# Two transformer blocks: hybrid attention, gated convolution, routed experts, feed-forward layers

A Trainium2 kernel in Tile, and a series of changes to it. Each change is traced through the code, then its result is given.

The kernel runs two layers of convolution, window and global attention and sixteen routed experts, then a second block of feed-forward, mixing and feed-forward, over 512 tokens of width 1024. Weights stream through `issue`, `take` and `rel`: the SP queue loads them into slots of tag `w` in `wp` (and `wx` during the experts), `self.cap` bounds how many are outstanding, and `take_hl` splits a weight into `hi` and `lo` tiles so that `mm3` can multiply in three passes. TensorE accumulates in PSUM tiles from `psa` (one bank each) and `psb` (two banks each); VectorE and ScalarE evacuate them, and together with GpSimd they normalise and combine. Semaphores are generated from the dependencies between tiles, and a tile takes a slot at its first write once the slot's previous tile has had all its accesses.

## The inputs

The reference program's inputs, by name, type and shape:

~~~text
x: float32 [1, 512, 1024]
c: float32 [1, 1024]
ctx: float32 [1, 256, 1024]
c_ctx: float32 [1024]
ada_w: float32 [2, 1024, 6144]
ada_b: float32 [2, 6144]
norm1_g: float32 [2, 1024]
norm2_g: float32 [2, 1024]
w_in: float32 [2, 1024, 2304]
conv_a_w: float32 [2, 3, 256]
conv_b_w: float32 [2, 31, 256]
conv_b_b: float32 [2, 256]
conv_ln_g: float32 [2, 256]
conv_ln_b: float32 [2, 256]
sink: float32 [2, 4]
q_norm_g: float32 [2, 64]
k_norm_g: float32 [2, 64]
w_out: float32 [2, 1024, 1024]
router_w: float32 [2, 1024, 16]
w_gate: float32 [2, 16, 1024, 1024]
w_up: float32 [2, 16, 1024, 1024]
w_down: float32 [2, 16, 1024, 1024]
final_g: float32 [1024]
positions_2: int32 [1, 512]
ffn1_norm_2: float32 [1, 1024]
ffn1_w_gate_2: float32 [1, 1024, 2816]
ffn1_w_up_2: float32 [1, 1024, 2816]
ffn1_w_down_2: float32 [1, 2816, 1024]
mix_norm_2: float32 [1, 1024]
w_in_2: float32 [1, 1024, 4000]
mla_q_norm_2: float32 [1, 256]
mla_w_uq_2: float32 [1, 256, 768]
mla_kv_norm_2: float32 [1, 128]
mla_w_ukv_2: float32 [1, 128, 1024]
diff_lam_q1_2: float32 [1, 64]
diff_lam_k1_2: float32 [1, 64]
diff_lam_q2_2: float32 [1, 64]
diff_lam_k2_2: float32 [1, 64]
diff_subln_2: float32 [1, 128]
w_proj_mla_2: float32 [1, 512, 1024]
w_proj_diff_2: float32 [1, 512, 1024]
w_out_2: float32 [1, 1024, 1024]
ffn2_norm_2: float32 [1, 1024]
ffn2_w_gate_2: float32 [1, 1024, 2816]
ffn2_w_up_2: float32 [1, 1024, 2816]
ffn2_w_down_2: float32 [1, 2816, 1024]
final_norm_2: float32 [1024]
~~~

## The kernel

This version passes the check below. Parts that the changes do not touch are left out, as marked.

~~~python
from contextlib import ExitStack
import concourse.bass as bass
import concourse.tile as tile
from concourse import mybir
F32 = mybir.dt.float32
F32R = mybir.dt.float32r
BF = mybir.dt.bfloat16
I32 = mybir.dt.int32
U32 = mybir.dt.uint32
AF = mybir.ActivationFunctionType
ALU = mybir.AluOpType
AX = mybir.AxisListType
PSUM = bass.MemoryType.PSUM
DRAM = bass.MemoryType.DRAM
D = 1024
S = 512
C = 256
NX = 4
NC = 2
EPS = 1e-6
NW = 6
NW2 = 7
NEG = -1.0e30
TWO_PI = 6.283185307179586
LAM_INIT = 0.8 - 0.6
PI_PARTS = (6.28125, 0.0019350051879882812, 3.0199159819e-07)
PV = {}
_n = 0
# ... lines 29 to 35 left out
NPV = _n
CT = {}
_n = 0
for _name, _w in (
    ("ident", 128), ("mgt", 128), ("mlt", 128), ("cos", 256), ("sin", 256),
    ("half", 1), ("quar", 1), ("invf", 24),
):
    CT[_name] = (_n, _w)
    _n += _w
NCT = _n
RV = {}
# ... lines 47 to 50 left out
NRV = _n
def MARK(_):
    pass
class Kern:
    def __init__(self, tc, ctx, a):
        self.tc, self.nc, self.a = tc, tc.nc, a
        nc = self.nc
        self.const = ctx.enter_context(tc.tile_pool(name="const", bufs=1))
        self.xy = ctx.enter_context(tc.tile_pool(name="xy", bufs=2))
        self.wp = ctx.enter_context(tc.tile_pool(name="wp", bufs=NW))
        self.smp = ctx.enter_context(tc.tile_pool(name="smp", bufs=3))
        self.wx = None
        self.psa = ctx.enter_context(tc.tile_pool(name="psa", bufs=4, space=PSUM))
        self.psb = ctx.enter_context(tc.tile_pool(name="psb", bufs=2, space=PSUM))
        self.dram = ctx.enter_context(tc.tile_pool(name="dram", bufs=1, space=DRAM))
        self.n = 0
        self.ring = []
        self.entries = []
        self.nissued = 0
# ... lines 70 to 73 left out
        self.load_consts()
    def nm(self, s):
        self.n += 1
        return f"{s}{self.n}"
    def phase(self, **pools):
        es = ExitStack()
        for name, bufs in pools.items():
            setattr(self, name, es.enter_context(self.tc.tile_pool(name=self.nm(name), bufs=bufs)))
        return es
    def w8(self, shape, dt=F32, s="w", pool=None):
        return (pool or self.wp).tile([128] + list(shape), dt, name=self.nm(s), tag="w")
    def one(self, pool, shape, dt=F32, s="o", bufs=None):
        return pool.tile([128] + list(shape), dt, name=self.nm(s), tag=s, bufs=bufs)
    def t2(self, shape=(512,), dt=F32, s="t"):
        return self.t2p.tile([128] + list(shape), dt, name=self.nm(s), tag="t2")
    def p3(self, shape=(768,), dt=F32, s="p"):
        return self.p3p.tile([128] + list(shape), dt, name=self.nm(s), tag="p3")
    def sm(self, w, tag, dt=F32, bufs=None):
        return self.smp.tile([128, w], dt, name=self.nm(tag), tag=tag, bufs=bufs)
    def pa(self, shape=(512,)):
        return self.psa.tile([128] + list(shape), F32, name=self.nm("pa"), tag="pa")
    def pb(self, shape=(1024,)):
        return self.psb.tile([128] + list(shape), F32, name=self.nm("pb"), tag="pb")
    def load_consts(self):
        nc, a, const = self.nc, self.a, self.const
        self.pv = const.tile([128, NPV], F32, name="pv")
        nc.scalar.dma_start(out=self.pv, in_=a["pv"])
        self.ct = const.tile([128, NCT], F32, name="ct")
        nc.scalar.dma_start(out=self.ct, in_=a["cst"])
        self.rv = const.tile([128, NRV], F32, name="rv")
        nc.gpsimd.dma_start(out=self.rv, in_=a["rowv"].to_broadcast([128, NRV]))
        self.ident = self.ctv("ident")
        self.identb = const.tile([128, 128], BF, name="identb")
        nc.vector.tensor_copy(self.identb, self.ident)
        self.mgt = const.tile([128, 128], BF, name="mgtb")
        nc.vector.tensor_copy(self.mgt, self.ctv("mgt"))
        self.mlt = const.tile([128, 128], BF, name="mltb")
        nc.vector.tensor_copy(self.mlt, self.ctv("mlt"))
        self.junk = const.tile([128, 1024], BF, name="junk")
    def pvv(self, name, i0=0, n=None):
        o, w = PV[name]
        n = w - i0 if n is None else n
        return self.pv[:, o + i0:o + i0 + n]
    def ctv(self, name):
        o, w = CT[name]
        return self.ct[:, o:o + w]
    def rvv(self, name, i0=0, n=None):
        o, w = RV[name]
        n = w - i0 if n is None else n
        return self.rv[:, o + i0:o + i0 + n]
    def issue(self):
        shape, ap, kind = self.entries[self.nissued]
        pool = self.wp
        if kind == "x" and self.wx is not None and (self.nissued - self.w0) % (NW + NW2) >= NW:
            pool = self.wx
        t = self.w8(shape, pool=pool)
        self.nc.sync.dma_start(out=t, in_=ap)
        self.ring.append(t)
        self.nissued += 1
    def pump(self):
        while self.nissued < len(self.entries) and self.nissued - self.nfree < self.cap:
            if self.cap > NW and self.entries[self.nissued][2] != "x":
                break
            self.issue()
    def take(self):
        if not self.ring:
            self.issue()
        self.ntaken += 1
        return self.ring.pop(0)
    def rel(self, n):
        self.nfree += n
        self.pump()
    def take_hl(self, pool=None):
        nc = self.nc
        w = self.take()
        shape = list(w.shape[1:])
        hi = self.w8(shape, F32R, "wh", pool)
        lo = self.w8(shape, F32R, "wl", pool)
        nc.scalar.copy(hi, w)
        nc.gpsimd.tensor_tensor(lo, w, hi.bitcast(F32), op=ALU.subtract)
        self.rel(1)
        return hi, lo
# ... lines 156 to 167 left out
    def rms_scale(self, src, nt):
        nc = self.nc
        ss = self.sm(nt, f"ss{nt}")
        for t in range(nt):
            nc.scalar.activation(out=self.junk, in_=src(t), func=AF.Square, accum_out=ss[:, t:t + 1])
        v = self.sm(nt, f"v{nt}")
        nc.vector.tensor_scalar(v, ss, 1.0 / D, EPS, op0=ALU.mult, op1=ALU.add)
        return self.rsqrt(v, nt)
    def split(self, src, hi, lo, eng=None):
        nc = self.nc
        nc.scalar.copy(hi, src)
        (eng or nc.gpsimd).tensor_tensor(lo, src, hi.bitcast(F32), op=ALU.subtract)
    def evac(self, out, in_):
        self.evn += 1
        if self.evn % 2:
            self.nc.scalar.copy(out, in_)
        else:
            self.nc.vector.tensor_copy(out, in_)
    def mm3(self, ps, l, r, first, last):
        nc = self.nc
        nc.tensor.matmul(ps, lhsT=l[0], rhs=r[0], start=first, stop=False)
        nc.tensor.matmul(ps, lhsT=l[0], rhs=r[1], start=False, stop=False)
        nc.tensor.matmul(ps, lhsT=l[1], rhs=r[0], start=False, stop=last)
    def norm_T(self, xs, nt, acol, bcol, hi, lo):
        nc = self.nc
        n = nt * 128
        for k in range(8):
            ps = self.pa()
            for t in range(nt):
                nc.tensor.transpose(ps[:, t * 128:(t + 1) * 128], xs(t)[:, k * 128:(k + 1) * 128], self.ident)
            f = self.t2((n,))
            if bcol is None:
                nc.vector.tensor_scalar(f, ps[:, :n], acol(k), None, op0=ALU.mult)
            else:
                nc.vector.tensor_scalar(f, ps[:, :n], acol(k), bcol(k), op0=ALU.mult, op1=ALU.add)
            self.split(f, hi(k), lo(k))
    def mods_round(self, l, r):
        MARK("mods_round")
        nc = self.nc
        ps = self.pa()
        for k in range(8):
            w = self.take()
            for g in range(4):
                nc.tensor.matmul(ps[32 * g:32 * g + 32, :], lhsT=self.sT[:, k, :], rhs=w[:, g * 512:(g + 1) * 512],
                                 start=(k == 0), stop=(k == 7))
            self.rel(1)
        md = self.t2()
        nc.scalar.copy(md, ps)
        pt = self.pa((4, 4, 32))
        for j in range(4):
            nc.tensor.transpose(pt[:, j].rearrange("p g m -> p (g m)"), md[:, j * 128:(j + 1) * 128], self.ident)
        for m in range(2):
            nc.vector.tensor_tensor(
                self.mods[l][:, m, r * 16:(r + 1) * 16].rearrange("p (g j) -> p g j", g=4),
                pt[:, :, :, m].rearrange("p j g -> p g j"),
                self.pvv("adab", l * 48 + r * 16, 16).rearrange("p (g j) -> p g j", g=4),
                op=ALU.add)
    def mod(self, l, m, i):
        return self.mods[l][:, m, i * 8:(i + 1) * 8]
    def affine(self, l, m, which):
        a = self.const.tile([128, 8], F32, name=self.nm("aff"))
        self.nc.vector.scalar_tensor_tensor(a, self.mod(l, m, 3 * which + 1), 1.0,
                                            self.pvv("n2" if which else "n1", l * 8, 8),
                                            op0=ALU.add, op1=ALU.mult)
        return a
    def row_bcast(self, vec, out, halves=None):
        nc = self.nc
        for h in range(2):
            ps = self.pa()
            for j in range(4):
                k = 4 * h + j
                nc.tensor.matmul(ps[:, j * 128:(j + 1) * 128], lhsT=vec[:, k:k + 1].to_broadcast([128, 128]),
                                 rhs=self.ident, start=True, stop=True)
            self.evac(out[:, h * 512:(h + 1) * 512], ps)
    def dense_entries(self, name, l, n0, n1, shape):
        for i in range(n0, n1):
            src = self.a[name][l, i] if l is not None else self.a[name][i]
            if len(shape) == 2:
                src = src.rearrange("p (a b) -> p a b", a=shape[0])
            self.entries.append((list(shape), src, "d"))
    def ada_entries(self, l, r):
        for k in range(8):
            self.entries.append(([2048], self.a["ada_w"][l * D + k * 128:l * D + (k + 1) * 128, r * 2048:(r + 1) * 2048], "a"))
    def expert_entries(self, l):
        for e in range(16):
            for nm in ("w_gate", "w_up", "w_down"):
                for q in range(4):
                    r0 = (l * 16 + e) * D + q * 256
                    self.entries.append(([2, 1024], self.a[nm][r0:r0 + 256, :].rearrange("(k p) f -> p k f", p=128), "x"))
# ... lines 257 to 269 left out
        def ffn(i):
            for f0, nf in ((0, 6), (6, 5)):
                for p in range(f0, f0 + nf):
                    self.dense_entries(f"f{i}g", None, p, p + 1, (8, 256))
                    self.dense_entries(f"f{i}u", None, p, p + 1, (8, 256))
                for h in range(2):
                    for q in range(3):
                        n = 4 if f0 == 0 or q < 2 else 2
                        r = (2 * f0 + 4 * q) * 128
                        self.entries.append(([n, 512], self.a[f"f{i}d"][r:r + n * 128, h * 512:(h + 1) * 512]
                                             .rearrange("(k p) f -> p k f", p=128), "d"))
# ... lines 281 to 291 left out
    def load_x(self, src, srcc):
        nc = self.nc
        if src is not None:
            self.x = [self.xy.tile([128, 2, 1024], F32, name=self.nm("x"), tag="xy") for _ in range(2)]
            for t in range(4):
                nc.scalar.dma_start(out=self.xt(t), in_=src[t * 128:(t + 1) * 128, :])
        if srcc is not None:
            self.xc = self.xy.tile([128, 2, 1024], F32, name=self.nm("xc"), tag="xyc", bufs=1)
            for t in range(2):
                nc.scalar.dma_start(out=self.ct_(t), in_=srcc[t * 128:(t + 1) * 128, :])
    def xt(self, t):
        return self.x[t // 2][:, t % 2]
    def ct_(self, t):
        return self.xc[:, t]
    def first_block(self):
        nc, a = self.nc, self.a
        self.load_x(a["x"], a["ctx"])
        self.sT = self.const.tile([128, 8, 32], F32, name="sT")
        nc.gpsimd.memset(self.sT, 0.0)
        nc.scalar.activation(out=self.sT[:, :, 0:2], in_=self.pvv("c").rearrange("p (k m) -> p k m", m=2), func=AF.Silu)
        self.mods = [self.const.tile([128, 2, 48], F32, name=f"mods{l}") for l in range(2)]
        self.pump()
        self.rope_angles()
        es = self.phase(t2p=4)
        self.mods_round(0, 0)
        es.close()
        for l in range(2):
            self.layer(l)
    def layer(self, l):
        nc = self.nc
        last = l == 1
        T = [(0, NX, self.xt), (1, NC, self.ct_)]
        es = self.phase(t2p=8, p3p=3)
        ea = self.phase(att=1)
        eh = self.phase(hp=1)
        MARK("norm")
        hT = []
        for m, nt, src in T:
            A = self.affine(l, m, 0)
            B = self.mod(l, m, 0)
# ... lines 332 to 340 left out
        yT = [self.xy.tile([128, 4, 512], F32, name=self.nm("y"), tag="xy") for _ in range(2)]
        y = [lambda k: yT[k // 4][:, k % 4]]
        if not last:
            ycT = self.xy.tile([128, 8, 256], F32, name=self.nm("yc"), tag="xyc", bufs=1)
            y.append(lambda k: ycT[:, k])
        kq = self.qkv_group(l, hT, last)
        ep = self.phase(ptp=2)
        self.attn_window(l, kq, y[0])
        self.attn_global(l, kq, y[0])
# ... lines 350 to 359 left out
        T = T[:1] if last else T
        eo = self.phase(yo=1, wo=4)
        self.out_proj(l, y, T)
        eo.close()
        es.close()
        self.moe(l, T)
    def conv_group(self, l, hT, y, last):
        MARK("conv_group")
        nc = self.nc
        sets = [(0, 512)] if last else [(0, 512), (1, 256)]
        hb = self.sm(62, "hb")
        nc.vector.tensor_scalar(hb, self.pvv("cwb", l * 62, 62), 0.5, None, op0=ALU.mult)
        def two(w, m, n):
            out = []
            for q in range(2):
                pp = self.pa()
                for k in range(8):
                    self.mm3(pp[:, :n], [t[:, k, q * 128:(q + 1) * 128] for t in w],
                             [h(k) for h in hT[m]], k == 0, k == 7)
                out.append(pp)
            return out
        for ch in range(2):
            w = self.take_hl()
            for m, n in sets:
                pv, pg = two(w, m, n)
                th = self.t2((n,))
                nc.scalar.activation(out=th, in_=pg[:, :n], func=AF.Tanh, scale=0.5)
                u = self.p3((n + 30,), s="u")
                nc.gpsimd.memset(u[:, 0:15], 0.0)
                nc.gpsimd.memset(u[:, n + 15:], 0.0)
                nc.vector.scalar_tensor_tensor(u[:, 15:15 + n], th, 1.0, pv[:, :n], op0=ALU.add, op1=ALU.mult)
                ac = y[m](2 + ch)
                nc.vector.tensor_scalar(ac, u[:, 0:n], hb[:, ch * 31:ch * 31 + 1], self.pvv("cbb", l * 2 + ch, 1),
                                        op0=ALU.mult, op1=ALU.add)
# ... lines 394 to 396 left out
        for ch in range(2):
            w = self.take_hl()
            for m, n in sets:
                pc, ph = two(w, m, n)
                ac = self.t2((n,))
                nc.scalar.copy(ac, pc[:, :n])
                u = self.p3((n + 2,), s="u")
                nc.gpsimd.memset(u[:, 0:1], 0.0)
                nc.gpsimd.memset(u[:, n + 1:], 0.0)
                nc.vector.tensor_tensor(u[:, 1:1 + n], ac, ph[:, :n], op=ALU.mult)
                cv = y[m](ch)
                wa = lambda j: self.pvv("cwa", l * 6 + ch * 3 + j, 1)
                nc.vector.tensor_scalar(cv, u[:, 0:n], wa(0), None, op0=ALU.mult)
                for j in (1, 2):
                    nc.vector.scalar_tensor_tensor(cv, u[:, j:j + n], wa(j), cv, op0=ALU.mult, op1=ALU.add)
        w = self.take_hl()
        for m, n in sets:
            for ch, pp in enumerate(two(w, m, n)):
                nc.vector.tensor_tensor(y[m](ch), y[m](ch), pp[:, :n], op=ALU.mult)
        for m, n in sets:
            nt = n // 128
            mv = self.sm(nt * 2, f"mv{nt}")
            mv3 = mv.rearrange("p (t s) -> p t s", s=2)
            z2 = [self.t2((2, 256), s="z") for _ in range(nt // 2)]
            zs = [z2[t // 2][:, t % 2] for t in range(nt)]
            for t in range(nt):
                pp = self.pa()
                for ch in range(2):
                    nc.tensor.transpose(pp[:, ch * 128:(ch + 1) * 128], y[m](2 + ch)[:, t * 128:(t + 1) * 128], self.ident)
                st = self.sm(6, "bst")
                nc.vector.bn_stats(out=st, in_=pp[:, 0:256])
                nc.vector.bn_aggr(out=mv3[:, t], in_=st)
                nc.scalar.copy(zs[t], pp[:, 0:256])
            v = self.sm(nt, f"v{nt}")
            nc.vector.tensor_scalar(v, mv3[:, :, 1], EPS, None, op0=ALU.add)
            r = self.rsqrt(v, nt)
            for t in range(nt):
                nc.vector.tensor_scalar(zs[t], zs[t], mv3[:, t, 0:1], r[:, t:t + 1], op0=ALU.subtract, op1=ALU.mult)
            for ch in range(2):
                pp = self.pa()
                for t in range(nt):
                    nc.tensor.transpose(pp[:, t * 128:(t + 1) * 128], zs[t][:, ch * 128:(ch + 1) * 128], self.ident)
                nc.scalar.activation(out=y[m](2 + ch), in_=pp[:, :n], func=AF.Silu,
                                     scale=self.pvv("lng", l * 2 + ch, 1), bias=self.pvv("lnb", l * 2 + ch, 1))
    def qkv_group(self, l, hT, last):
        MARK("qkv_group")
        nc = self.nc
        qT = self.one(self.att, (2, 2, 512), s="qT")
        qcT = self.one(self.att, (2, 2, 256), s="qcT") if not last else None
        kT = [self.one(self.att, (2, 768), s=f"kT{i}") for i in range(2)]
        V = self.one(self.att, (6, 2, 128), s="V")
        W = [self.take_hl() for _ in range(2)]
        order = [(0, t) for t in range(NX)] + [(1, t) for t in range(NC)]
        cosb = self.ctv("cos").rearrange("p (t d) -> p t d", t=4)
        sinb = self.ctv("sin").rearrange("p (t a b i) -> p t a b i", t=4, a=2, b=2)
        for kind in range(2):
            if kind == 1:
                W = [self.take_hl() for _ in range(2)]
            for m, t in order:
                c0 = 256 if (m == 1 and last) else 0
                pp = self.pa()
                for k in range(8):
                    self.mm3(pp[:, c0:512], [h(k)[:, t * 128:(t + 1) * 128] for h in hT[m]],
                             [w[:, k % 4, c0:512] for w in W[k // 4]], k == 0, k == 7)
                kt = t + 4 * m
                nc.scalar.copy(V[:, kt, kind, :], pp[:, 384:512])
                h0 = c0 // 64
# ... lines 464 to 482 left out
                kd = lambda ap: ap[:, c0 and 0 or 256:].rearrange("p (h d) -> p h d", d=64)
                nq = 0 if c0 else 256
                kout = out[:, 256:512].rearrange("p (h u d) -> p h u d", h=2, u=2)
                if m == 0:
# ... lines 487 to 515 left out
    def soft(self, ps, n, scale, sink=None, lam=None):
# ... lines 517 to 527 left out
        P = []
# ... lines 529 to 549 left out
    def pT(self, P, n):
        nc = self.nc
        kc = n // 128
        PT = self.ptp.tile([128, kc, 256], F32, name=self.nm("PT"), tag="PT")
# ... lines 554 to 562 left out
    def pv_out(self, V, kind, PTs, kts, dst):
        nc = self.nc
        po = self.pa()
        kc = len(kts)
        for c in range(kc):
            for kv in range(2):
                nc.tensor.matmul(po[64 * kv:64 * kv + 64, 0:256], lhsT=V[:, kts[c], kind, kv * 64:(kv + 1) * 64],
                                 rhs=PTs[kv][:, c, :], start=(c == 0), stop=(c == kc - 1))
        for g in range(2):
            self.evac(dst(g), po[:, g * 128:(g + 1) * 128])
    def attn_window(self, l, kq, y):
# ... lines 574 to 576 left out
        for n in range(4):
# ... lines 578 to 581 left out
            for kv in range(2):
# ... lines 583 to 600 left out
                P = self.soft(ps, nk, 0.125, self.rvv("sink", l * 4 + 2 * kv, 2))
# ... lines 602 to 604 left out
    def attn_global(self, l, kq, y):
# ... lines 606 to 608 left out
        for n in range(4):
            PTs = []
            for kv in range(2):
# ... lines 612 to 619 left out
                P = self.soft(ps, 768, 0.125)
                PTs.append(self.pT(P, 768))
            self.pv_out(V, 1, PTs, list(range(6)), lambda g, n=n: y(6 + g)[:, n * 128:(n + 1) * 128])
    def attn_ctx(self, l, kq, y):
# ... lines 624 to 626 left out
        for kind in range(2):
            for n in range(2):
                PTs = []
                for kv in range(2):
# ... lines 631 to 636 left out
                    P = self.soft(ps, 256, 0.125, self.rvv("sink", l * 4 + 2 * kv, 2) if kind == 0 else None)
                    PTs.append(self.pT(P, 256))
                self.pv_out(V, kind, PTs, [4, 5], lambda g, n=n, kind=kind: y(4 + 2 * kind + g)[:, n * 128:(n + 1) * 128])
    def out_proj(self, l, y, T):
        MARK("out_proj")
        nc = self.nc
        yh = []
        for m, nt, _ in T:
            n = nt * 128
            hi = self.one(self.yo, (8, n), F32R, f"yh{m}")
            lo = self.one(self.yo, (8, n), F32R, f"yl{m}")
            for k in range(8):
                self.split(y[m](k), hi[:, k], lo[:, k])
            yh.append((hi, lo))
        if l == 0:
            self.load_x(self.a["x"], self.a["ctx"])
        else:
            self.load_x(self.xsave, None)
        g1 = []
        for m, nt, _ in T:
            g = self.one(self.yo, (1024,), s=f"g1{m}")
            self.row_bcast(self.mod(l, m, 2), g)
            g1.append(g)
        Ws = [[self.take_hl(self.wo if h else None) for _ in range(2)] for h in range(2)]
        for h in range(2):
            W = Ws[h]
            for m, nt, src in T:
                for t in range(nt):
                    pp = self.pa()
                    for k in range(8):
                        self.mm3(pp, [z[:, k, t * 128:(t + 1) * 128] for z in yh[m]],
                                 [w[:, k % 4] for w in W[k // 4]], k == 0, k == 7)
                    f = self.t2()
                    nc.vector.tensor_tensor(f, pp, g1[m][:, h * 512:(h + 1) * 512], op=ALU.mult)
                    xs = src(t)[:, h * 512:(h + 1) * 512]
                    nc.gpsimd.tensor_tensor(xs, xs, f, op=ALU.add)
    def route(self, l, m, nt, src):
        MARK("route")
        nc = self.nc
        cap = nt * 128 // 8
        dup = 128 // cap
        n = nt * 128
        A = self.affine(l, m, 1)
        B = self.mod(l, m, 3)
        r = self.rms_scale(src, nt)
        xs = self.one(self.rt, (nt, 1024), s="xs")
        xd = self.dram.tile([n, 1024], F32, name=self.nm("xd"))
        for t in range(nt):
            x_ = xs[:, t]
            nc.vector.tensor_scalar(x_, src(t), r[:, t:t + 1], None, op0=ALU.mult)
            nc.scalar.dma_start(out=xd[t * 128:(t + 1) * 128, :], in_=x_)
        hT = self.one(self.rt, (8, n), s="h2T")
        for k in range(8):
            ps = self.pa()
            for t in range(nt):
                nc.tensor.transpose(ps[:, t * 128:(t + 1) * 128], xs[:, t, k * 128:(k + 1) * 128], self.ident)
            if k % 2:
                nc.vector.tensor_scalar(hT[:, k], ps[:, :n], A[:, k:k + 1], B[:, k:k + 1], op0=ALU.mult, op1=ALU.add)
# ... lines 695 to 731 left out
        nc.tensor.transpose(pt[:, 16:32], vals[0:16], self.ident[0:16, 0:16])
        ig = self.sm(32, f"ig{m}", bufs=1)
        nc.vector.tensor_copy(ig, pt[:, 0:32])
        gi = self.sm(16, f"gi{m}", I32, bufs=1)
        nc.vector.tensor_scalar(gi, ig[:, 0:16], float(dup), self.ctv("half" if dup == 2 else "quar"),
                                op0=ALU.mult, op1=ALU.add)
        return dict(A=A, B=B, ig=ig, gi=gi, xd=xd, dup=dup, cap=cap, m=m, nt=nt)
    def gather(self, R, e):
        nc = self.nc
        dup, cap = R["dup"], R["cap"]
        w = 1024 // dup
        g = self.t2((w,), s="gat")
        nc.gpsimd.indirect_dma_start(
            out=g, out_offset=None, in_=R["xd"].rearrange("t (h w) -> (t h) w", h=dup),
            in_offset=bass.IndirectOffsetOnAxis(ap=R["gi"][:, e:e + 1], axis=0))
        nj = w // 128
# ... lines 748 to 750 left out
        X = self.t2((8, cap), s="X")
        Xv = X.rearrange("p (h j) c -> p h j c", h=dup)
        pv = ps[:, :w].rearrange("p (j h c) -> p h j c", j=nj, h=dup)
        bc = lambda v: v.rearrange("p (h j) -> p h j", h=dup)[:, :, :, None].to_broadcast([128, dup, nj, cap])
        nc.vector.tensor_tensor(Xv, pv, bc(R["A"]), op=ALU.mult)
        nc.vector.tensor_tensor(Xv, Xv, bc(R["B"]), op=ALU.add)
        return X
    def expert_up(self, R, X, Wg, Wu):
        nc = self.nc
        dup, cap = R["dup"], R["cap"]
        w = 1024 // dup
        pp = self.pb((2, 512)) if dup == 2 else self.pa((2, 256))
        for i, W in enumerate((Wg, Wu)):
            for k in range(8):
                for h in range(dup):
                    nc.tensor.matmul(pp[h * cap:(h + 1) * cap, i, 0:w], lhsT=X[:, k], rhs=W[k // 2][:, k % 2, h * w:(h + 1) * w],
                                     start=(k == 0), stop=(k == 7))
        s = self.t2((w,), s="s")
# ... lines 769 to 771 left out
    def expert_T(self, R, s):
        nc = self.nc
        dup, cap = R["dup"], R["cap"]
        w = 1024 // dup
        nj = w // 128
        pt = self.pa()
        for j in range(nj):
            nc.tensor.transpose(pt[:, j * 128:(j + 1) * 128], s[:, j * 128:(j + 1) * 128], self.ident)
        hT = self.t2((nj, dup, cap), s="hT")
        self.evac(hT.rearrange("p j h c -> p (j h c)"), pt[:, :w])
        return hT
    def expert_down(self, R, e, hT, Wd, Y, g2):
        nc = self.nc
        dup, cap = R["dup"], R["cap"]
        w = 1024 // dup
        nj = w // 128
        py = self.pa()
        for k in range(8):
            for h in range(dup):
                nc.tensor.matmul(py[h * cap:(h + 1) * cap, 0:w], lhsT=hT[:, k % nj, k // nj],
                                 rhs=Wd[k // 2][:, k % 2, h * w:(h + 1) * w], start=(k == 0), stop=(k == 7))
        per = dup
        o = (e % per) * cap
        for h in range(dup):
            sl = slice(h * cap, (h + 1) * cap)
            nc.vector.scalar_tensor_tensor(Y[o:o + cap, h * w:(h + 1) * w], py[sl, 0:w], R["ig"][sl, 16 + e:17 + e],
                                           g2[sl, h * w:(h + 1) * w], op0=ALU.mult, op1=ALU.mult)
    def combine(self, R, e, Y, src):
        nc = self.nc
        dup, cap, nt = R["dup"], R["cap"], R["nt"]
        n = nt * 128
        yh = self.one(self.yp, (2, 1024), F32R, "Yh")
        self.split(Y, yh[:, 0], yh[:, 1])
        oh = self.t2((n,), F32R, s="oh")
        for d in range(dup):
            sl = slice(d * cap, (d + 1) * cap)
            ee = e - dup + 1 + d
            nc.vector.tensor_scalar(oh[sl], self.iota[sl, :n], R["ig"][sl, ee:ee + 1], None, op0=ALU.is_equal)
        for t in range(nt):
            for h in range(2):
                ps = self.pa()
                for i in range(2):
                    nc.tensor.matmul(ps, lhsT=oh[:, t * 128:(t + 1) * 128], rhs=yh[:, i, h * 512:(h + 1) * 512],
                                     start=(i == 0), stop=(i == 1))
                xs = src(t)[:, h * 512:(h + 1) * 512]
                nc.vector.tensor_tensor(xs, xs, ps, op=ALU.add)
    def moe(self, l, T):
        MARK("moe")
        nc = self.nc
        ew = self.phase(wx=NW2)
        self.w0 = self.nfree
        es = self.phase(t2p=10)
        er = self.phase(rt=1)
        R, g2 = [], []
        for m, nt, src in T:
            R.append(self.route(l, m, nt, src))
        er.close()
        ey = self.phase(yp=1)
        self.iota = self.one(self.yp, (512,), s="iota")
        nc.gpsimd.iota(self.iota, pattern=[[1, 512]], base=0, channel_multiplier=0, allow_small_or_imprecise_dtypes=True)
        for m, nt, src in T:
            g = self.one(self.yp, (1024,), s=f"g2{m}")
            self.row_bcast(self.mod(l, m, 5), g)
            g2.append(g)
        MARK("experts")
        Y = [None, None]
        self.cap = NW + NW2
        self.pump()
        X = [self.gather(r, 0) for r in R]
        pend = []
        for e in range(16):
            Wg = [self.take() for _ in range(4)]
            Wu = [self.take() for _ in range(4)]
            ss = [self.expert_up(R[0], X[0], Wg, Wu)]
            Xn = [self.gather(R[0], e + 1)] if e < 15 else []
            for f in pend:
                f()
            pend = []
            if len(R) > 1:
                ss.append(self.expert_up(R[1], X[1], Wg, Wu))
                if e < 15:
                    Xn.append(self.gather(R[1], e + 1))
            self.rel(8)
            X = Xn
            Wd = [self.take() for _ in range(4)]
            for r, s_ in zip(R, ss):
                m = r["m"]
                if e % r["dup"] == 0:
                    Y[m] = self.one(self.yp, (1024,), s=f"Y{m}", bufs=2 - m)
                self.expert_down(r, e, self.expert_T(r, s_), Wd, Y[m], g2[m])
                if r is R[-1]:
                    self.rel(4)
                if e % r["dup"] == r["dup"] - 1:
                    pend.append(lambda r=r, e=e, y_=Y[m], src=T[m][2]: self.combine(r, e, y_, src))
        for f in pend:
            f()
        self.wx = None
        self.cap = 2
        self.pump()
        if l == 0:
            self.xsave = self.dram.tile([512, 1024], F32, name="xsave")
            for t in range(4):
                nc.scalar.dma_start(out=self.xsave[t * 128:(t + 1) * 128, :], in_=self.xt(t))
        ey.close()
        es.close()
        ew.close()
    def rope_angles(self):
# ... lines 879 to 907 left out
        for name, o, h in (("mla", 0, 16), ("diff", 16, 8)):
            c = const.tile([128, 4, 2, h], F32, name=f"rc{name}")
            z = const.tile([128, 4, 2, h], F32, name=f"rs{name}")
# ... lines 911 to 921 left out
        self.lam = const.tile([128, 1], F32, name="lamb")
        nc.vector.tensor_tensor(self.lam, le[:, 0:1], le[:, 1:2], op=ALU.subtract)
        nc.vector.tensor_scalar(self.lam, self.lam, LAM_INIT, None, op0=ALU.add)
        self.sub8 = const.tile([128, 1], F32, name="sub8")
        nc.vector.tensor_scalar(self.sub8, self.pvv("subln"), 1.0 - LAM_INIT, None, op0=ALU.mult)
        es.close()
    def rotate(self, which, t, src, dst, nh, h):
        nc = self.nc
        c, z = self.rot[which]
        w = 2 * h
        t1 = self.t2((nh, w), s="r1")
        t2 = self.t2((nh, w), s="r2")
        nc.vector.tensor_tensor(t1, src, c[:, t].rearrange("p a i -> p (a i)")[:, None, :].to_broadcast([128, nh, w]), op=ALU.mult)
        for i in range(2):
            nc.vector.tensor_tensor(t2[:, :, i * h:(i + 1) * h], src[:, :, (1 - i) * h:(2 - i) * h],
                                    z[:, t, i, None, :].to_broadcast([128, nh, h]), op=ALU.mult)
        nc.gpsimd.tensor_tensor(dst, t1, t2, op=ALU.add)
    def normed_T(self, gain):
        nc = self.nc
        r = self.rms_scale(self.xt, NX)
        hi = self.one(self.hp, (8, 512), F32R, "hh")
        lo = self.one(self.hp, (8, 512), F32R, "hl")
        es = self.phase(xsp=1)
        xs = self.one(self.xsp, (4, 1024), s="xs")
        for t in range(NX):
            nc.vector.tensor_scalar(xs[:, t], self.xt(t), r[:, t:t + 1], None, op0=ALU.mult)
        self.norm_T(lambda t: xs[:, t], NX, lambda k: self.pvv(gain, k, 1), None, lambda k: hi[:, k], lambda k: lo[:, k])
        es.close()
        return hi, lo
    def row_norm(self, name, out):
        MARK("row_norm")
        nc = self.nc
        r = self.rms_scale(self.xt, NX)
        es = self.phase(rw=1)
        g = self.one(self.rw, (1024,), s="row")
        nc.gpsimd.dma_start(out=g, in_=self.a[name].to_broadcast([128, 1024]))
        for t in range(NX):
            nc.vector.scalar_tensor_tensor(out(t), self.xt(t), r[:, t:t + 1], g, op0=ALU.mult, op1=ALU.mult)
        es.close()
    def ffn(self, gain):
        MARK("ffn")
        nc = self.nc
        es = self.phase(t2p=8, hp=1)
        hT = self.normed_T(gain)
        ef = self.phase(hf=1)
        fh = self.one(self.hf, (12, 512), F32R, "fh")
        fl = self.one(self.hf, (12, 512), F32R, "fl")
        for nf in (12, 10):
            for p in range(nf // 2):
                Wg = self.take_hl()
                Wu = self.take_hl()
                for q in range(2):
                    pg, pu = self.pa(), self.pa()
                    for W, pp in ((Wg, pg), (Wu, pu)):
                        for k in range(8):
                            self.mm3(pp, [w[:, k, q * 128:(q + 1) * 128] for w in W], [h[:, k] for h in hT], k == 0, k == 7)
                    s = self.t2()
                    nc.scalar.activation(out=s, in_=pg, func=AF.Silu)
                    nc.vector.tensor_tensor(s, s, pu, op=ALU.mult)
                    self.split(s, fh[:, 2 * p + q], fl[:, 2 * p + q], nc.vector)
            for h in range(2):
                acc = [self.pb((2, 512)) for _ in range(2)]
                for q in range(3):
                    n = min(4, nf - 4 * q)
                    W = self.take_hl()
# ... lines 987 to 991 left out
                for t in range(NX):
                    xs = self.xt(t)[:, h * 512:(h + 1) * 512]
                    nc.vector.scalar_tensor_tensor(xs, acc[t // 2][:, t % 2], 0.5, xs, op0=ALU.mult, op1=ALU.add)
        ef.close()
        es.close()
    def mix(self):
        MARK("mix")
        nc = self.nc
        es = self.phase(t2p=6, hp=1)
        hT = self.normed_T("mixn")
        save = self.dram.tile([512, 1024], F32, name="xsave2")
        for t in range(NX):
            nc.scalar.dma_start(out=save[t * 128:(t + 1) * 128, :], in_=self.xt(t))
        y = [self.xy.tile([128, 4, 512], F32, name=self.nm("y"), tag="xy") for _ in range(2)]
        V = self.xy.tile([128, 4, 512], F32, name="Vm", tag="xyc", bufs=1)
        tile_T = lambda t: [h[:, :, t * 128:(t + 1) * 128] for h in hT]
        def z_group(n, tail):
            W = [self.take_hl() for _ in range(2)]
            for t in range(NX):
                pp = self.pa()
                hh = tile_T(t)
                for k in range(8):
                    self.mm3(pp[:, :n], [h[:, k] for h in hh], [w[:, k % 4] for w in W[k // 4]], k == 0, k == 7)
                tail(t, pp)
# ... lines 1016 to 1049 left out
        W = self.take_hl()
# ... lines 1051 to 1065 left out
        W = self.take_hl()
# ... lines 1067 to 1077 left out
        for n in range(4):
            nk = (n + 1) * 128
            for p in range(4):
# ... lines 1081 to 1087 left out
                P = self.soft(ps, nk, 96.0 ** -0.5)
                PT = self.pT(P, nk)
# ... lines 1090 to 1099 left out
        def tail_qk(i):
            def f(t, pp):
                o = self.t2(s="dq")
                nc.scalar.copy(o, pp)
                v = lambda a: a.rearrange("p (h d) -> p h d", h=8)[:, :, 0:16]
                self.rotate("diff", t, v(pp), v(o), 8, 8)
                pt = self.pa((4, 128))
                for j in range(4):
                    nc.tensor.transpose(pt[:, j], o[:, j * 128:(j + 1) * 128], self.ident)
                self.evac(qk[i][:, :, t * 128:(t + 1) * 128], pt)
            return f
# ... lines 1111 to 1113 left out
        for n in range(4):
            nk = (n + 1) * 128
            po = self.pb((4, 128))
            for h in range(4):
# ... lines 1118 to 1124 left out
                P = self.soft(ps, nk, 0.125, lam=self.lam)[0]
# ... lines 1126 to 1128 left out
                PT = self.t2((4, 128), s="dPT")
# ... lines 1130 to 1175 left out
        for h in range(2):
            W = [self.take_hl() for _ in range(2)]
# ... lines 1178 to 1185 left out
    def second_block(self):
        self.row_norm("final_g", self.xt)
        self.ffn("f1n")
        self.mix()
        self.ffn("f2n")
        es = self.phase(fin=1)
        o = self.one(self.fin, (4, 1024), s="fo")
        self.row_norm("final_norm", lambda t: o[:, t])
        for t in range(NX):
            self.nc.sync.dma_start(out=self.a["out"][t * 128:(t + 1) * 128, :], in_=o[:, t])
        es.close()
def body(tc, a):
    with ExitStack() as ctx:
        K = Kern(tc, ctx, a)
        K.all_entries()
        K.first_block()
        K.second_block()
def layout(i):
    import numpy as np
    f = np.float32
    def part(v):
        return np.ascontiguousarray(v).reshape(-1, 128).T
    o = {}
    o["x"] = i["x"][0]
    o["ctx"] = i["ctx"][0]
    o["ada_w"] = i["ada_w"].reshape(2 * D, 6 * D)
    for n in ("w_gate", "w_up", "w_down"):
# ... lines 1213 to 1224 left out
    o["lamv"] = np.concatenate([i[f"diff_lam_{n}_2"][0] for n in ("q1", "k1", "q2", "k2")])[None]
    j = np.arange(128)
    row = (np.arange(S) // 64).astype(f)
    col = (np.arange(S) % 64).astype(f)
    inv = (f(10000.0) ** (-np.arange(16, dtype=f) / f(16))).astype(f)
    ang = np.concatenate([row[:, None] * inv, row[:, None] * inv, col[:, None] * inv, col[:, None] * inv], 1).astype(np.float64)
    sgn = np.concatenate([-np.ones(16), np.ones(16), -np.ones(16), np.ones(16)])
    tok = lambda v: v.reshape(4, 128, 64).transpose(1, 0, 2).reshape(128, 256)
    iv = [float(500000.0) ** (-2.0 * np.arange(h) / (2 * h)) for h in (16, 8)]
    k = dict(ident=np.eye(128), mgt=np.where(j[None] > j[:, None], NEG, 0.0), mlt=np.where(j[None] < j[:, None], NEG, 0.0),
             cos=tok(np.cos(ang)), sin=tok(np.sin(ang) * sgn),
             half=(j // 64)[:, None], quar=(j // 32)[:, None], invf=np.tile(np.concatenate(iv), (128, 1)))
    o["cst"] = np.concatenate([k[n] for n in CT], 1).astype(f)
    wi = i["w_in"].reshape(2, 8, 128, 2304)
    gw = 256
    ca = lambda g, c: wi[..., g * gw + c * 128:g * gw + (c + 1) * 128]
    ent = []
# ... lines 1242 to 1250 left out
    o["w_in"] = np.ascontiguousarray(np.stack(ent, 1))
    wo = i["w_out"]
    rows = [wo[:, r * 128:(r + 1) * 128] for r in range(4)]
    for kind in range(2):
        for g in range(2):
            b = 512 + kind * 256
            rows.append(np.concatenate([wo[:, b + g * 64:b + g * 64 + 64], wo[:, b + 128 + g * 64:b + 128 + g * 64 + 64]], 1))
    wo = np.stack(rows, 1)
    o["w_out"] = np.ascontiguousarray(np.stack(
        [wo[:, kk * 4:kk * 4 + 4, :, h * 512:(h + 1) * 512].transpose(0, 2, 1, 3).reshape(2, 128, 2048)
         for h in range(2) for kk in range(2)], 1))
    o["posi"] = np.ascontiguousarray(i["positions_2"][0].reshape(4, 128).T)
    o["final_g"] = i["final_g"][None]
    o["final_norm"] = i["final_norm_2"][None]
    def stat(w, per):
        k = w.shape[0] // 128
        n = w.shape[1] // per
        return np.ascontiguousarray(w.reshape(k, 128, n, per).transpose(2, 1, 0, 3).reshape(n, 128, k * per))
    def mov(w, per, kk=4):
        k = w.shape[0] // 128
        n = w.shape[1] // per
        return np.ascontiguousarray(w.reshape(k // kk, kk, 128, n, per).transpose(3, 0, 2, 1, 4).reshape(n * (k // kk), 128, kk * per))
# ... lines 1273 to 1287 left out
def kernel(**inputs):
    import numpy as np
    import concourse.bacc as bacc
    from concourse.bass_utils import run_bass_kernel_spmd
    arrays = {n: np.ascontiguousarray(v) for n, v in layout({n: np.asarray(v) for n, v in inputs.items()}).items()}
    nc = bacc.Bacc("TRN2", target_bir_lowering=False, num_devices=1)
    a = {n: nc.dram_tensor(n, v.shape, mybir.dt.from_np(v.dtype), kind="ExternalInput").ap() for n, v in arrays.items()}
    a["out"] = nc.dram_tensor("out", (S, D), F32, kind="ExternalOutput").ap()
    with tile.TileContext(nc) as tc:
        body(tc, a)
    r = run_bass_kernel_spmd(nc, [arrays], core_ids=[0])
    return r.results[0]["out"].reshape(1, S, D)
~~~

## The check

Each version is built for the chip and then run in the instruction-level simulator with its race detector on. The run must end, and the outputs must be finite and agree with the reference within bounds. A version can fail by a data race (a PSUM bank conflict among them), a semaphore race, a deadlock, NaN or inf, wrong values, a read of memory that it has not written, or a refusal by the build. The simulator fills memory that was never written with NaN and refuses most reads of bytes that still belong to an earlier tile. Tile gives a tile its slot at its first write; tiles of one tag take their slots in the order in which the code first writes them, while other ready work may be reordered; a deadlock over slots is found when the kernel is built.

## Change 1, to the kernel above

This one passes the check and is taken as given; a later change starts from it.

~~~diff
--- before.py
+++ after.py
@@ -60,7 +60,8 @@
         self.wp = ctx.enter_context(tc.tile_pool(name="wp", bufs=NW))
         self.smp = ctx.enter_context(tc.tile_pool(name="smp", bufs=3))
         self.wx = None
-        self.psa = ctx.enter_context(tc.tile_pool(name="psa", bufs=4, space=PSUM))
+        self.psa = ctx.enter_context(tc.tile_pool(name="psa", bufs=2, space=PSUM))
+        self.psd = ctx.enter_context(tc.tile_pool(name="psd", bufs=2, space=PSUM))
         self.psb = ctx.enter_context(tc.tile_pool(name="psb", bufs=2, space=PSUM))
         self.dram = ctx.enter_context(tc.tile_pool(name="dram", bufs=1, space=DRAM))
         self.n = 0
@@ -92,6 +93,8 @@
         return self.smp.tile([128, w], dt, name=self.nm(tag), tag=tag, bufs=bufs)
     def pa(self, shape=(512,)):
         return self.psa.tile([128] + list(shape), F32, name=self.nm("pa"), tag="pa")
+    def pd(self, shape=(512,)):
+        return self.psd.tile([128] + list(shape), F32, name=self.nm("pd"), tag="pd")
     def pb(self, shape=(1024,)):
         return self.psb.tile([128] + list(shape), F32, name=self.nm("pb"), tag="pb")
     def load_consts(self):
@@ -204,7 +207,7 @@
     def mods_round(self, l, r):
         MARK("mods_round")
         nc = self.nc
-        ps = self.pa()
+        ps = self.pd()
         for k in range(8):
             w = self.take()
             for g in range(4):
@@ -213,7 +216,7 @@
             self.rel(1)
         md = self.t2()
         nc.scalar.copy(md, ps)
-        pt = self.pa((4, 4, 32))
+        pt = self.pd((4, 4, 32))
         for j in range(4):
             nc.tensor.transpose(pt[:, j].rearrange("p g m -> p (g m)"), md[:, j * 128:(j + 1) * 128], self.ident)
         for m in range(2):
@@ -321,7 +324,7 @@
         nc = self.nc
         last = l == 1
         T = [(0, NX, self.xt), (1, NC, self.ct_)]
-        es = self.phase(t2p=8, p3p=3)
+        es = self.phase(t2p=7, p3p=3, cu=1)
         ea = self.phase(att=1)
         eh = self.phase(hp=1)
         MARK("norm")
@@ -372,7 +375,7 @@
         def two(w, m, n):
             out = []
             for q in range(2):
-                pp = self.pa()
+                pp = self.pd()
                 for k in range(8):
                     self.mm3(pp[:, :n], [t[:, k, q * 128:(q + 1) * 128] for t in w],
                              [h(k) for h in hT[m]], k == 0, k == 7)
@@ -384,7 +387,7 @@
                 pv, pg = two(w, m, n)
                 th = self.t2((n,))
                 nc.scalar.activation(out=th, in_=pg[:, :n], func=AF.Tanh, scale=0.5)
-                u = self.p3((n + 30,), s="u")
+                u = self.one(self.cu, (542,), s="u", bufs=1)[:, :n + 30]
                 nc.gpsimd.memset(u[:, 0:15], 0.0)
                 nc.gpsimd.memset(u[:, n + 15:], 0.0)
                 nc.vector.scalar_tensor_tensor(u[:, 15:15 + n], th, 1.0, pv[:, :n], op0=ALU.add, op1=ALU.mult)
@@ -400,7 +403,7 @@
                 pc, ph = two(w, m, n)
                 ac = self.t2((n,))
                 nc.scalar.copy(ac, pc[:, :n])
-                u = self.p3((n + 2,), s="u")
+                u = self.one(self.cu, (542,), s="u", bufs=1)[:, :n + 2]
                 nc.gpsimd.memset(u[:, 0:1], 0.0)
                 nc.gpsimd.memset(u[:, n + 1:], 0.0)
                 nc.vector.tensor_tensor(u[:, 1:1 + n], ac, ph[:, :n], op=ALU.mult)
@@ -420,7 +423,7 @@
             z2 = [self.t2((2, 256), s="z") for _ in range(nt // 2)]
             zs = [z2[t // 2][:, t % 2] for t in range(nt)]
             for t in range(nt):
-                pp = self.pa()
+                pp = self.pd()
                 for ch in range(2):
                     nc.tensor.transpose(pp[:, ch * 128:(ch + 1) * 128], y[m](2 + ch)[:, t * 128:(t + 1) * 128], self.ident)
                 st = self.sm(6, "bst")
@@ -657,9 +660,8 @@
             g = self.one(self.yo, (1024,), s=f"g1{m}")
             self.row_bcast(self.mod(l, m, 2), g)
             g1.append(g)
-        Ws = [[self.take_hl(self.wo if h else None) for _ in range(2)] for h in range(2)]
         for h in range(2):
-            W = Ws[h]
+            W = [self.take_hl() for _ in range(2)]
             for m, nt, src in T:
                 for t in range(nt):
                     pp = self.pa()
@@ -759,7 +761,7 @@
         nc = self.nc
         dup, cap = R["dup"], R["cap"]
         w = 1024 // dup
-        pp = self.pb((2, 512)) if dup == 2 else self.pa((2, 256))
+        pp = self.pb((2, 512)) if dup == 2 else self.pd((2, 256))
         for i, W in enumerate((Wg, Wu)):
             for k in range(8):
                 for h in range(dup):
@@ -785,7 +787,7 @@
         dup, cap = R["dup"], R["cap"]
         w = 1024 // dup
         nj = w // 128
-        py = self.pa()
+        py = self.pd()
         for k in range(8):
             for h in range(dup):
                 nc.tensor.matmul(py[h * cap:(h + 1) * cap, 0:w], lhsT=hT[:, k % nj, k // nj],
@@ -808,13 +810,12 @@
             ee = e - dup + 1 + d
             nc.vector.tensor_scalar(oh[sl], self.iota[sl, :n], R["ig"][sl, ee:ee + 1], None, op0=ALU.is_equal)
         for t in range(nt):
+            ps = self.pb()
             for h in range(2):
-                ps = self.pa()
                 for i in range(2):
-                    nc.tensor.matmul(ps, lhsT=oh[:, t * 128:(t + 1) * 128], rhs=yh[:, i, h * 512:(h + 1) * 512],
-                                     start=(i == 0), stop=(i == 1))
-                xs = src(t)[:, h * 512:(h + 1) * 512]
-                nc.vector.tensor_tensor(xs, xs, ps, op=ALU.add)
+                    nc.tensor.matmul(ps[:, h * 512:(h + 1) * 512], lhsT=oh[:, t * 128:(t + 1) * 128],
+                                     rhs=yh[:, i, h * 512:(h + 1) * 512], start=(i == 0), stop=(i == 1))
+            nc.vector.tensor_tensor(src(t), src(t), ps, op=ALU.add)
     def moe(self, l, T):
         MARK("moe")
         nc = self.nc
@@ -971,7 +972,7 @@
                 Wg = self.take_hl()
                 Wu = self.take_hl()
                 for q in range(2):
-                    pg, pu = self.pa(), self.pa()
+                    pg, pu = self.pd(), self.pa()
                     for W, pp in ((Wg, pg), (Wu, pu)):
                         for k in range(8):
                             self.mm3(pp, [w[:, k, q * 128:(q + 1) * 128] for w in W], [h[:, k] for h in hT], k == 0, k == 7)
~~~

## Change 2, on top of change 1

~~~diff
--- before.py
+++ after.py
@@ -436,7 +436,7 @@
             for t in range(nt):
                 nc.vector.tensor_scalar(zs[t], zs[t], mv3[:, t, 0:1], r[:, t:t + 1], op0=ALU.subtract, op1=ALU.mult)
             for ch in range(2):
-                pp = self.pa()
+                pp = self.pd()
                 for t in range(nt):
                     nc.tensor.transpose(pp[:, t * 128:(t + 1) * 128], zs[t][:, ch * 128:(ch + 1) * 128], self.ident)
                 nc.scalar.activation(out=y[m](2 + ch), in_=pp[:, :n], func=AF.Silu,
@@ -457,7 +457,7 @@
                 W = [self.take_hl() for _ in range(2)]
             for m, t in order:
                 c0 = 256 if (m == 1 and last) else 0
-                pp = self.pa()
+                pp = self.pd()
                 for k in range(8):
                     self.mm3(pp[:, c0:512], [h(k)[:, t * 128:(t + 1) * 128] for h in hT[m]],
                              [w[:, k % 4, c0:512] for w in W[k // 4]], k == 0, k == 7)
@@ -660,11 +660,12 @@
             g = self.one(self.yo, (1024,), s=f"g1{m}")
             self.row_bcast(self.mod(l, m, 2), g)
             g1.append(g)
+        Ws = [[self.take_hl(self.wo if h else None) for _ in range(2)] for h in range(2)]
         for h in range(2):
-            W = [self.take_hl() for _ in range(2)]
+            W = Ws[h]
             for m, nt, src in T:
                 for t in range(nt):
-                    pp = self.pa()
+                    pp = self.pd()
                     for k in range(8):
                         self.mm3(pp, [z[:, k, t * 128:(t + 1) * 128] for z in yh[m]],
                                  [w[:, k % 4] for w in W[k // 4]], k == 0, k == 7)
~~~

The change moves the accumulators of `qkv_group`, `out_proj` and the last `conv_group` transposes from `psa` to `psd`, and takes both halves of the `out_proj` weights before the loop. Two things are to be checked: whether `wp` and `wo` can hold all of `Ws` before any matmul frees a slot, and whether every `pd` tile's readers precede the write that reuses its slot.

`Ws` makes four `take_hl` calls. The two for `h = 0` write `hi` and `lo` into `wp`, four of its six slots. The two for `h = 1` pass `self.wo`, opened by `eo = self.phase(yo=1, wo=4)`, and fill its four slots. With `self.cap` at 2, as `moe` sets it before the second layer, two raw weights stand in `wp` beside the first four: 4 + 2 = 6. The value for the first layer is on a line left out, but the kernel above takes the same `Ws` from the same pools with that value, and it passes. A raw weight of the second half is read only by `nc.scalar.copy(hi, w)` and the subtraction into `lo`, so its slot returns for the next load without any matmul. `Ws` is complete before the loop begins.

`psd` has two slots, one bank each. In `out_proj`, 24 matmuls fill `pp`, then `nc.vector.tensor_tensor(f, pp, ...)` reads it before the next trip's `self.pd()`. In `qkv_group`, `pp` is rebound every trip, after the copy into `V` has read it. In `conv_group`, the products into `y[m](ch)` read the last pair from `two`, `bn_stats` and the copy into `zs[t]` read the next tiles, and the Silu reads each final `pp`. Every call of `pd` stands in the diffs of changes 1 and 2; `pv` in `conv_group` is read only after the Tanh has read `pg`, but the two slots hold that pair, and no other reader needs a later `pd` tile, so every reuse has its release behind it.

Verdict: it passes the check.

Result: the version passed the check.

## Change 3, to the kernel above

~~~diff
--- before.py
+++ after.py
@@ -18,8 +18,8 @@
 NX = 4
 NC = 2
 EPS = 1e-6
-NW = 6
-NW2 = 7
+NW = 5
+NW2 = 8
 NEG = -1.0e30
 TWO_PI = 6.283185307179586
 LAM_INIT = 0.8 - 0.6
~~~

The change sets `NW` to 5 and `NW2` to 8, moving one weight slot from `wp` to `wx`. Two things are to be checked: whether two consecutive `take_hl` calls find `wp` slots for their `hi` and `lo` tiles beside the loaded and prefetched weights, and whether `issue` alternates between `wp` and `wx` in an order that the releases in `moe` can serve.

`wp` now has five slots of tag `w`, shared by raw weights and the `hi` and `lo` tiles. `moe` sets `self.cap = 2`, so in the second layer, and in the first if the starting value on a line left out is also 2, `pump` keeps two raw weights, a and b. Take `W = [self.take_hl() for _ in range(2)]` in `qkv_group`. The first call writes hi_a and lo_a, and `self.rel(1)` loads c; a is then released. The second call writes hi_b, so b, c, hi_a, lo_a and hi_b fill all five slots. `nc.gpsimd.tensor_tensor(lo, w, hi.bitcast(F32), op=ALU.subtract)` needs a sixth for lo_b.

That subtraction reads b and hi_b, so both stay. The `take` that uses c comes later. All six passes of `order` read hi_a and lo_a; the first needs lo_b at `k` = 4, so its `pp` is never finished, and the later passes cannot start, since their `pa` tiles come in code order after tiles that wait for this `pp`. No slot comes free, and the circle is closed.

`issue` places entries 0 to 4 of each 13 in `wp` and 5 to 12 in `wx`, and `moe` releases 8 and 4 in order under a cap of 13. That order is served; the build stops at lo_b.

Verdict: it deadlocks.

Result: the version deadlocked.

~~~text
DeadlockException: Deadlock detected!
Tile wl91_425 (needed by I-427, InstTensorTensor from kernel.py::153) is waiting for a slot of tag 'w' of pool 'wp' (bufs=5); all of that tag's slots are held by w26_206, w89_422, wh87_418, wh90_424, wl88_419.
If the tiles on a line above must be live at the same time, raise bufs= for their tag or give some of them another tag.
  line 1296, in kernel: with tile.TileContext(nc) as tc:
~~~

## Change 4, on top of change 2

~~~diff
--- before.py
+++ after.py
@@ -788,7 +788,7 @@
         dup, cap = R["dup"], R["cap"]
         w = 1024 // dup
         nj = w // 128
-        py = self.pd()
+        py = self.pa()
         for k in range(8):
             for h in range(dup):
                 nc.tensor.matmul(py[h * cap:(h + 1) * cap, 0:w], lhsT=hT[:, k % nj, k // nj],
@@ -811,12 +811,13 @@
             ee = e - dup + 1 + d
             nc.vector.tensor_scalar(oh[sl], self.iota[sl, :n], R["ig"][sl, ee:ee + 1], None, op0=ALU.is_equal)
         for t in range(nt):
-            ps = self.pb()
             for h in range(2):
+                ps = self.pa()
                 for i in range(2):
-                    nc.tensor.matmul(ps[:, h * 512:(h + 1) * 512], lhsT=oh[:, t * 128:(t + 1) * 128],
-                                     rhs=yh[:, i, h * 512:(h + 1) * 512], start=(i == 0), stop=(i == 1))
-            nc.vector.tensor_tensor(src(t), src(t), ps, op=ALU.add)
+                    nc.tensor.matmul(ps, lhsT=oh[:, t * 128:(t + 1) * 128], rhs=yh[:, i, h * 512:(h + 1) * 512],
+                                     start=(i == 0), stop=(i == 1))
+                xs = src(t)[:, h * 512:(h + 1) * 512]
+                nc.vector.tensor_tensor(xs, xs, ps, op=ALU.add)
     def moe(self, l, T):
         MARK("moe")
         nc = self.nc
@@ -973,7 +974,7 @@
                 Wg = self.take_hl()
                 Wu = self.take_hl()
                 for q in range(2):
-                    pg, pu = self.pd(), self.pa()
+                    pg, pu = self.pa(), self.pa()
                     for W, pp in ((Wg, pg), (Wu, pu)):
                         for k in range(8):
                             self.mm3(pp, [w[:, k, q * 128:(q + 1) * 128] for w in W], [h[:, k] for h in hT], k == 0, k == 7)
~~~

The change moves `py` in `expert_down` and `pg` in `ffn` from `psd` to `psa`, and makes `combine` use one `pa` tile and one add per half. Two things are to be checked: whether `ffn` can hold `pg` and `pu` together in the two `psa` slots, and whether `expert_T`, `expert_down` and `combine` each have their `pa` tile read before its slot is reused.

`pg` and `pu` are 512 fp32 columns each, one bank, and together they fill `psa`. For each `q`, 24 matmuls write `pg` and 24 write `pu`; the Silu reads `pg` into `s`, and `nc.vector.tensor_tensor(s, s, pu, op=ALU.mult)` reads `pu`. The next `pg` waits for that Silu and the next `pu` for that product. Neither reader needs another `pa` tile: `s` is a `t2` tile, and `acc` comes from `psb`. Two slots suffice.

`expert_T` fills one `pt` and `self.evac` reads it before returning. `expert_down` fills one `py`, which `dup` operations read into `Y`. `combine` fills `ps` with two matmuls per half, and the add reads it before the next `self.pa()`; two halves of 512 columns cover the row of 1024.

`moe` calls the deferred `combine` after `expert_up`, whose `pp` lies in `psb` or `psd`. That call comes before `expert_down` needs the next `Y` slot, and `split` reads `Y` without PSUM. `gather` likewise reads its `ps` into `Xv` before it returns. Each function thus drains its own `pa` tile, and every slot comes free in code order.

Verdict: it passes the check.

Result: the version passed the check.
